# A change to a kernel

A Trainium2 kernel in raw Bass for eight cores. Each change is traced through the code before it is run; then its result is given, and at the end why.

## The inputs

From the reference program:

~~~python
D_MODEL = 2048
BATCH = 1
SEQ = 256
DEPTH = 1
DEC_BATCH = 8
DEC_SEQ = 4
PAST_LEN = 2048
PAGE_SIZE = 128
HEAD_DIM = 128
MLSTM_HEADS = 8
GDN_HEADS = 8
MLSTM_WIDTH = MLSTM_HEADS * HEAD_DIM
GDN_WIDTH = GDN_HEADS * HEAD_DIM
MIX_WIDTH = MLSTM_WIDTH + GDN_WIDTH
CONV_W = 4
N_META = 16
CHUNK = 64
D_FF = -(-8 * D_MODEL // (3 * 256)) * 256
EPS = 1e-6
IN_SIZES = (MLSTM_WIDTH,) * 4 + (MLSTM_HEADS,) * 2 + (GDN_WIDTH,) * 4 + (GDN_HEADS,) * 2
IN_COLS = sum(IN_SIZES)
kernel_name = "hymba_mlstm_gdn_decode_step"
_drawn_inputs = setup_inputs
def setup_inputs(seed: int = 0) -> dict:
    key = jax.random.key(seed)
    ks = jax.random.split(key, 32)
    f32 = jnp.float32
    nrm = lambda k, shape, s: jax.random.normal(k, shape, f32) * s
    gain = lambda k, shape: 1.0 + 0.05 * jax.random.normal(k, shape, f32)
    dt = jnp.exp(jax.random.uniform(ks[20], (DEPTH, GDN_HEADS), f32, np.log(1e-3), np.log(1e-1)))
    return {
        "x_prompt": nrm(ks[0], (BATCH, SEQ, D_MODEL), 1.0),
        "x_sample": nrm(ks[1], (DEC_BATCH, DEC_SEQ, D_MODEL), 1.0),
        "state_mlstm_C": nrm(ks[2], (DEPTH, DEC_BATCH, MLSTM_HEADS, HEAD_DIM, HEAD_DIM), 0.1),
        "state_mlstm_n": nrm(ks[3], (DEPTH, DEC_BATCH, MLSTM_HEADS, HEAD_DIM), 0.5),
        "state_mlstm_m": 2.0 + nrm(ks[4], (DEPTH, DEC_BATCH, MLSTM_HEADS), 1.0),
        "state_gdn_S": nrm(ks[5], (DEPTH, DEC_BATCH, GDN_HEADS, HEAD_DIM, HEAD_DIM), 0.05),
        "state_gdn_conv": nrm(ks[6], (DEPTH, DEC_BATCH, CONV_W - 1, 3 * GDN_WIDTH), 0.5),
        "meta_tokens": nrm(ks[7], (N_META, D_MODEL), 1.0),
        "norm_pre_mix": gain(ks[8], (DEPTH, D_MODEL)),
        "norm_post_mix": gain(ks[9], (DEPTH, D_MODEL)),
        "norm_pre_ffn": gain(ks[10], (DEPTH, D_MODEL)),
        "norm_post_ffn": gain(ks[11], (DEPTH, D_MODEL)),
        "w_in": nrm(ks[12], (DEPTH, D_MODEL, IN_COLS), D_MODEL ** -0.5),
        "mlstm_b_i": nrm(ks[13], (DEPTH, MLSTM_HEADS), 0.1),
        "mlstm_b_f": 3.0 + nrm(ks[14], (DEPTH, MLSTM_HEADS), 0.5),
        "mlstm_norm": gain(ks[15], (DEPTH, MLSTM_HEADS, HEAD_DIM)),
        "gdn_conv_w": nrm(ks[16], (DEPTH, CONV_W, 3 * GDN_WIDTH), CONV_W ** -0.5),
        "gdn_A_log": jnp.log(jax.random.uniform(ks[17], (DEPTH, GDN_HEADS), f32, 1.0, 16.0)),
        "gdn_dt_bias": jnp.log(jnp.expm1(dt)),
        "gdn_norm": gain(ks[18], (DEPTH, GDN_HEADS, HEAD_DIM)),
        "w_out": nrm(ks[19], (DEPTH, MIX_WIDTH, D_MODEL), MIX_WIDTH ** -0.5),
        "w_gate_up": nrm(ks[21], (DEPTH, D_MODEL, 2 * D_FF), D_MODEL ** -0.5),
        "w_down": nrm(ks[22], (DEPTH, D_FF, D_MODEL), D_FF ** -0.5),
    }
def setup_inputs(seed=0):
    import zlib
    import numpy as np
    out = dict(_drawn_inputs(seed))
    spreads = {}
    factors = {}
    for name, (base, spread) in spreads.items():
        noise = np.random.default_rng([zlib.crc32(name.encode()), seed]).standard_normal(out[name].shape)
        drawn = base * np.exp(spread * noise) if base else spread * noise
        out[name] = __import__('jax').numpy.asarray(drawn.astype(out[name].dtype))
    for name, factor in factors.items():
        out[name] = (out[name] * factor).astype(out[name].dtype)
    return out
~~~

## The kernel

This version passes the check below. Parts that the changes do not touch are left out, as marked.

~~~python
from contextlib import ExitStack
import numpy as np
import concourse.bass as bass
from concourse import mybir
F32 = mybir.dt.float32
F32R = mybir.dt.float32r
U8 = mybir.dt.uint8
ALU = mybir.AluOpType
ACT = mybir.ActivationFunctionType
CORES = 8
P = 128
D = 2048
KT = D // P
H = 8
# ... lines 15 to 18 left out
OWN = OWN_P + DEC
# ... lines 20 to 27 left out
LO = 64
# ... lines 29 to 55 left out
    return sum(n for _, _, n in extents(lv))
# ... lines 57 to 103 left out
class Steps:
    def __init__(self, sem, names):
        self.sem, self.names, self.done = sem, names.split(), 0
    def at(self, it, name):
        return it * len(self.names) + self.names.index(name) + 1
    def step(self, name):
        assert self.names[self.done % len(self.names)] == name, (name, self.names[self.done % len(self.names)])
        self.done += 1
        return self.sem, 1
def need(eng, *steps):
    for c, it, name in steps:
        if it >= 0:
            eng.wait_ge(c.sem, c.at(it, name))
U_OUT = 8 * H
U_FF = U_OUT + KT
# ... lines 119 to 122 left out
_at = FF_ORDER.index
# ... lines 124 to 128 left out
UNITS = U_FF + len(FF_ORDER)
OUT_ORDER = [x for h in range(H) for x in (h, H + h)]
T0, T3, GK, GV, MK, MV = 0, 3, 4, 5, 6, 7
DONE = [2, 4, 6, 8, 16, 24, 32, 40]
# ... lines 133 to 140 stand in the diff
    for u in range(UNITS):
        if u == U_OUT + early:
            turn = list(range(early, early + late)) + turn
            last += [U_OUT - 1] * late
# ... lines 145 to 153 left out
MIX_AT = U_FF + RAW_SLOTS + LATE_RAW
STATES_AT = (MIX_AT + 1, MIX_AT + 2)
RAW_PLACES = RAW_SLOTS + LATE_RAW + 1 + len(STATES_AT)
RAW_AT, RAW_BEFORE = places(RAW_SLOTS, LATE_RAW, (MIX_AT,) + STATES_AT)
RAW_USE = [RAW_AT[:u + 1].count(RAW_AT[u]) for u in range(UNITS)]
HI_AHEAD = HI_SLOTS
SPLIT = [u for u in range(UNITS) if is_split(u)]
HI_COUNT = {u: n + 1 for n, u in enumerate(SPLIT)}
# ... lines 162 to 167 stand in the diff
FIRST_ROUND = ["cols"] + ROUND
LAST_ROUND = [x + (x + 1) // 2 if isinstance(x, int) else x for x in ROUND]
ROUNDS = [FIRST_ROUND] + [ROUND] * (H - 2) + [LAST_ROUND]
def parts_before(order):
# ... lines 172 to 180 left out
def build_layer(nc, A, O):
    with ExitStack() as ctx:
        def sb(name, shape, dt=F32, c=ctx):
            return c.enter_context(nc.sbuf_tensor(name, shape, dt))
        def sem(name):
            return ctx.enter_context(nc.semaphore(name))
        raw_w = ExitStack()
        raw = [sb(f"raw{i}", [P, 2048], F32, raw_w) for i in range(RAW_SLOTS)]
# ... lines 189 to 198 left out
        x_own = sb("x_own", [P, KT, OWN], F32, late_w)
        late_w.close()
        ctx.enter_context(nc.sbuf_tensor("u_room", [P, max(KT * TU, (LATE_RAW - 1) * 2048 + KT * OWN)], F32))
        early = ExitStack()
        u_own = sb("u_own", [P, KT, LO + HQ], F32R, early)
        head_sel = sb("head_sel", [H, H, P], F32, early)
        early.close()
        raw.append(sb(f"raw{len(raw)}", [P, 2048], F32, early))
        early.close()
        wlo.append(sb(f"wlo{len(wlo)}", [P, 2048], F32R, early))
        early.close()
        ctx.enter_context(nc.sbuf_tensor("early_room", [P, KT * (LO + HQ) + H * P], F32))
        wg = ExitStack()
# ... lines 212 to 217 stand in the diff
        eps_c = sb("eps_c", [P, 2])
        convw = sb("convw", [P, TAPS * 3 * H])
        conv_in = sb("conv_in", [P, 3, H, HALO])
        conv_out = sb("conv_out", [P, 3, H, 2 * HALO])
# ... lines 222 to 237 left out
        def C(name, rows=P):
            a, b = CONST_AT[name]
            return cst[0:rows, a:b]
        ident, ones, mean = C("ident"), C("ones"), C("mean")
# ... lines 242 to 248 left out
        sq = m_("sq", [P, T + OWN])
# ... lines 250 to 263 left out
        osq, g_mix, gates_zo, g_gate = l_("osq", [P, OWN]), l_("g_mix", [P, OWN]), l_("gates_zo", [P, 2, OWN]), l_("g_gate", [P, OWN])
# ... lines 265 to 267 left out
        hm, hsq, m_mix = l_("hm", [P, P]), l_("hsq", [P, P]), l_("m_mix", [P, OWN])
# ... lines 269 to 279 left out
        x_t = sb("x_t", [P, KT, TU], F32, x_ctx)
        x_ctx.close()
        f_ctx = ExitStack()
        f_ = lambda name, shape, dt=F32: sb(name, shape, dt, f_ctx)
        y_rows = f_("y_rows", [LO + OWN, D])
        u2 = f_("u2", [P, KT, LO + OWN], F32R)
# ... lines 286 to 292 stand in the diff
        extra_w.close()
        wlo.append(sb(f"wlo{len(wlo)}", [P, 2048], F32R, f_ctx))
        f_ctx.close()
        raw += raw_states
# ... lines 297 to 304 left out
        psum = ctx.enter_context(nc.psum_tensor("psum", [P, 8, 512], F32))
        raw_in = [sem(f"raw_in{i}") for i in range(RAW_PLACES)]
        last_in = [sem(f"last_in{i}") for i in range(LAST_PARTS)]
        hi_done, lo_done, unit_done = sem("hi_done"), sem("lo_done"), sem("unit_done")
        x_in = [sem(f"x_in{i}") for i in range(4)]
        norms_in, const_in, small_in, joins_in, gates_in, states_in, x_own_in = (sem(n) for n in (
            "norms_in", "const_in", "small_in", "joins_in", "gates_in", "states_in", "x_own_in"))
        stored, states_out, y_stored, ffn_pads = sem("stored"), sem("states_out"), sem("y_stored"), sem("ffn_pads")
        a_pool = Steps(sem("a_pool"), "eps upad sq0 sq1 once zst zcs pads")
        a_act = Steps(sem("a_act"), "sq2 sq3 uo ln r rc0 rc1 ea abs exp ln1 bexp iexp em eg end wl kh")
        a_dve = Steps(sem("a_dve"), "xn0 xn1 xn2 xn3 ulo gates z0 z1 z2 z3 li0 li1 yf0 yf1 yf2 an lf lb sp lfv lgv bsc gsc c t8 mx ng msc rown it wlp wls ngg kh0 kh1 kh2 kh3"
                      + " gb gown egi nb bc mo joins cols")
        a_pe = Steps(sem("a_pe"), "gates ss rc sel cols")
        ev = Steps(sem("ev"), "t tqq tqs tqz tqm")
        kv = Steps(sem("kv"), "gk gv mk mv")
        n_pe = Steps(sem("n_pe"), "tq")
        n_pool = Steps(sem("n_pool"), "padq pad save saveq samp sampq")
        n_conv = Steps(sem("n_conv"), " ".join(f"c{c}{i}" for c in "qkv" for i in range(TAPS)))
        n_dve = Steps(sem("n_dve"), "kp ks qp qs vp vs")
        n_act = Steps(sem("n_act"), "k1 k2 k3 esq v1 v2 v3")
        lvs = range(1, LEVELS)
        g_pe = Steps(sem("g_pe"), names_in(ROUND, False))
        g_act = Steps(sem("g_act"), "ln rs decx deco z1 z2 z3 vb0 vb1 vb2 osq oln ors mixhi")
        g_dve = Steps(sem("g_dve"), "bct e0 e1 e2 eo kn qn qeg nat qkd u0 t0 p1 t1 u1 kh0 kh1 p2 t2 u2 kh2 kh3 p3 t3 u3 p4 t4 u4 gate p5 t5 u5 p6 u6"
                      " w0 s1 x1 w1 s2 x2 w2 ss sp omul omix mixlo")
        g_pool = Steps(sem("g_pool"), "ui")
# ... lines 331 to 344 stand in the diff
            return lo_done, LO_COUNT[u]
        def parts_of(u):
            w = LAST_W if u == UNITS - 1 else 2048
            return [(a, a + w) for a in range(0, 2048, w)]
        def arrival(u, n):
            return (last_in[n], 16) if u == UNITS - 1 else (raw_in[RAW_AT[u]], 16 * RAW_USE[u])
        def split_hi(act, u):
            if HI_BEFORE[u] >= 0:
                act.wait_ge(unit_done, HI_BEFORE[u] + 1)
            for n, (a, b) in enumerate(parts_of(u)):
                act.wait_ge(*arrival(u, n))
                act.activation(whi[HI_AT[u]][:, a:b], raw[RAW_AT[u]][:, a:b], ACT.Copy).then_inc(hi_done, 1)
        def split_lo(eng, u):
            for n, (a, b) in enumerate(parts_of(u)):
                eng.wait_ge(hi_done, HI_COUNT[u] + n)
                eng.tensor_tensor(wlo[RAW_AT[u]][:, a:b], raw[RAW_AT[u]][:, a:b], whi[HI_AT[u]][:, a:b].bitcast(F32),
                                  ALU.subtract).then_inc(lo_done, 1)
        def split_half(dve, u, half):
            dve.wait_ge(hi_done, HI_COUNT[u])
            at = slice(1024 * half, 1024 * half + 1024)
            ins = dve.tensor_tensor(wlo[RAW_AT[u]][:, at], raw[RAW_AT[u]][:, at], whi[HI_AT[u]][:, at].bitcast(F32), ALU.subtract)
            if half:
                ins.then_inc(lo_done, 1)
# ... lines 368 to 380 left out
        by8 = lambda t: t[:, :, :].rearrange("p (b k) t -> p b k t", b=2)
        banks8 = lambda b: psum[:, b:b + 2, 0:8 * OWN].rearrange("p b (k t) -> p b k t", k=8)
        weights8 = lambda n: norms[:, n * KT:n * KT + KT].rearrange("p (b k) -> p b k", b=2).unsqueeze(3).to_broadcast([P, 2, 8, OWN])
        each_tile = lambda t: t[:, :].unsqueeze(1).to_broadcast([P, KT, OWN])
# ... lines 385 to 388 left out
        def _(sp):
            for q in range(4):
                sp.dma_start(x_t[:, 4 * q:4 * q + 4, :], A["x_t"][:, 4 * q:4 * q + 4, :]).then_inc(x_in[q], 16)
            sp.dma_start(wg_raw[:, :, :], A["w_gates"]).then_inc(gates_in, 16)
            for u in range(UNITS):
                if u == 5:
                    sp.dma_start(states[:, :, :], A["states"]).then_inc(states_in, 16)
                if u == MIX_AT:
                    sp.wait_ge(ffn_pads, 1)
                if u in STATES_AT:
                    sp.wait_ge(states_out, 16 * 2 * H)
                if RAW_BEFORE[u] >= 0:
                    sp.wait_ge(unit_done, RAW_BEFORE[u] + 1)
                if u < U_OUT:
                    src = A["w_in"][u]
                elif u < U_FF:
                    src = A["w_out"][OUT_ORDER[u - U_OUT]]
                else:
                    kind, g, i = FF_ORDER[u - U_FF]
                    src = A["w_gate_up"][8 * g + i] if kind == "gu" else A["w_down"][4 * g + i]
                for n, (a, b) in enumerate(parts_of(u)):
                    sp.dma_start(raw[RAW_AT[u]][:, a:b], src[:, a:b]).then_inc(arrival(u, n)[0], 16)
                if u == 1:
                    for dst, name in ((convw, "convw"), (conv_in, "conv_in"), (head_sel, "head_sel"), (row_c, "scan"),
                                      (valid, "valid"), (bias8, "bias8"), (mp, "m_in")):
                        src = A[name]
                        sp.dma_start(dst[tuple(slice(None) for _ in src.shape)], src).then_inc(small_in, 16)
                if RAW_BEFORE[u] == U_OUT - 1 > RAW_BEFORE[u - 1]:
# ... lines 417 to 426 stand in the diff
            pool.memset(r_own[:, :], 0.0)
            pool.memset(eps_c[:, 1:2], 1.0).then_inc(*a_pool.step("eps"))
            pool.memset(u_own[:, :, HQ:LO].bitcast(F32), 0.0).then_inc(*a_pool.step("upad"))
            for q in (0, 1):
                need(pool, (a_dve, 0, f"xn{q}"))
                pool.tensor_tensor(four(x_t, q), four(x_t, q), four(x_t, q), ALU.mult).then_inc(*a_pool.step(f"sq{q}"))
            need(pool, (a_pe, 0, "ss"))
            pool.memset(mix[:, :, OWN:LO].bitcast(F32), 0.0).then_inc(*a_pool.step("once"))
# ... lines 435 to 439 left out
            def cached_rows(h):
                need(pool, (n_conv, h - 1, "cv3"))
                pool.wait_ge(small_in, 16 * SMALL)
                pool.tensor_copy(stage_q[:, HALO + OWN_P:2 * HALO + OWN_P], conv_in[:, 0, h, :]).then_inc(*n_pool.step("padq"))
                pool.tensor_copy(stage[:, :, SAMPLE_AT - HALO:SAMPLE_AT], conv_in[:, 1:3, h, :]).then_inc(*n_pool.step("pad"))
            def last_rows(h):
                need(pool, (kv, h, "gv"))
                pool.tensor_copy(conv_out[:, 1:3, h, 0:HALO], stage[:, :, NP:NP + HALO]).then_inc(*n_pool.step("save"))
                pool.tensor_copy(conv_out[:, 0, h, 0:HALO], stage_q[:, OWN_P:OWN_P + HALO]).then_inc(*n_pool.step("saveq"))
                pool.tensor_copy(conv_out[:, 1:3, h, HALO:], stage[:, :, STAGE_W - HALO:STAGE_W]).then_inc(*n_pool.step("samp"))
                pool.tensor_copy(conv_out[:, 0, h, HALO:], stage_q[:, HQ:HQ + HALO]).then_inc(*n_pool.step("sampq"))
            def identities(h):
                need(pool, (g_pe, h - 1, "w2"))
                pool.tensor_tensor(uinv[:, 0:T], C("ident3"), C("ident3"), ALU.mult).then_inc(*g_pool.step("ui"))
            def store_states(h):
                need(pool, (g_dve, h, "sp"), (m_dve, h, "cn"))
                pool.dma_start(O["states"][:, h, :], states[:, h, :]).then_inc(states_out, 16)
                pool.dma_start(O["p_states"][:, h, :], p_states[:, h, :]).then_inc(states_out, 16)
# ... lines 458 to 464 left out
            pool.dma_start(O["m"], m_out[:, :]).then_inc(stored, 16)
# ... lines 466 to 476 left out
            pool.memset(h_st[:, :, :, OWN:LO].bitcast(F32), 0.0).then_inc(ffn_pads, 1)
            need(pool, (n_pool, H - 1, "sampq"))
            pool.dma_start(O["conv"], conv_out[:, :, :, :]).then_inc(stored, 16)
        @block.scalar
        def _(act):
            act.add_instruction(mybir.InstLoadActFuncSet(name=nc.get_next_instruction_name(), act_func_set_id=EXP_LN_SET,
                                                         engine=mybir.EngineType.Activation))
            act.dma_start(norms[:, :], A["norms"]).then_inc(norms_in, 16)
            act.dma_start(cst[:, :], A["table"]).then_inc(const_in, 16)
            def runner(own, it):
                def s(name, out, in_, fn, *needs, dep=True, **kw):
                    need(act, *needs)
                    if dep and own.done:
                        act.wait_ge(own.sem, own.done)
                    act.activation(out, in_, fn, **kw).then_inc(*own.step(name))
# ... lines 492 to 504 left out
            def own_rows(h):
                act.wait_ge(unit_done, 8 * h + T3 + 1)
# ... lines 507 to 541 left out
            split_hi(act, 9)
            swish(0, "k")
            squares_kq(0)
            split_hi(act, 10)
            swish(0, "v")
            split_hi(act, 11)
            def filling(h):
                hi = lambda g, i: (lambda: split_hi(act, 8 * g + i))
                todo = []
                if h + 1 < H:
                    todo += [(6, hi(h + 2, 0)), (9, hi(h + 2, 1)), (21, hi(h + 2, 2)), (27, hi(h + 2, 3)), (DONE[T3], lambda: own_rows(h + 1)),
# ... lines 553 to 559 stand in the diff
                        todo.pop(0)[1]()
                return go
            for h in range(H):
                go = filling(h)
# ... lines 564 to 566 left out
                g("ln", sq[:, :], b4[:, 0:T + OWN], ACT.Ln, (g_pe, h, "ss"), bias=eps)
                g("rs", sq[:, :], sq[:, :], ACT.Exp, scale=-0.5)
                g("decx", dec[:, :], dec[:, :], ACT.Exp, (g_dve, h, "e2"), dep=False)
                g("deco", dec_own[:, :], dec_own[:, :], ACT.Exp, (g_dve, h, "eo"), dep=False)
# ... lines 571 to 583 left out
                m("v2", v_tok[0:OWN, 2, 0:P], b7[0:OWN, 2 * P:3 * P], ACT.Copy, dep=False)
                go(PARTS_BEFORE["m_num"])
                m("absd", den[0:OWN, :], b7[0:OWN, P:CN], ACT.Abs, (m_pe, h, "num"), (m_dve, h - 1, "mix"))
                go(PARTS_BEFORE["x1"])
                m("hsq", hsq[0:OWN, :], hm[0:OWN, :], ACT.Square, (m_dve, h, "h"), dep=False, accum_out=h_sum[0:OWN, :])
                m("ln", h_sum[0:OWN, :], h_sum[0:OWN, :], ACT.Ln, scale=1.0 / P, bias=eps_c[0:OWN, 0:1])
                m("rs", h_sum[0:OWN, :], h_sum[0:OWN, :], ACT.Exp, scale=-0.5)
                go(PARTS_BEFORE["o"])
                g("osq", osq[:, :], b4[:, P + OWN:P + 2 * OWN], ACT.Square, (g_pe, h, "o"), (g_dve, h - 1, "omul"), dep=False)
                go(PARTS_BEFORE["ms"])
                g("oln", osq[:, :], b4[:, P + 2 * OWN:P + 3 * OWN], ACT.Ln, (g_pe, h, "ms"), bias=eps)
                g("ors", osq[:, :], osq[:, :], ACT.Exp, scale=-0.5)
                go(PARTS_BEFORE["m_tro"] + 4)
                g("mixhi", mix[:, H + h, 0:OWN], g_mix[:, :], ACT.Copy, (g_dve, h, "omix"), dep=False)
                m("mixhi", mix[:, h, 0:OWN], m_mix[:, :], ACT.Copy, (m_dve, h, "mix"), dep=False)
                go(99)
            def half(t, n):
                return t[:, 8 * n:8 * n + 8, :]
            def squares_of_rows(s, rows_at, at, pe_steps):
# ... lines 603 to 626 stand in the diff
                if kind == "gu" and j == 7:
                    act.wait_ge(unit_done, u + 1)
                    s("g", gu_rows[:, 0, :], psum[0:LO + OWN, 0, :], ACT.Copy, (f_pe, g - 1, "sel"), (o_act, 0, "r2"), dep=False,
                      scale=r_ffn[0:LO + OWN, :])
                if u + HI_AHEAD < UNITS:
                    split_hi(act, u + HI_AHEAD)
                if i in HIDDEN_AT:
# ... lines 634 to 636 left out
                    s("e", fe[:, :, :], gt, ACT.Exp, (f_pe, gg, "sel"), (f_dve, gg - 1, "a"), scale=-1.0)
                    s("l", fe[:, :, :], fe[:, :, :], ACT.Ln, bias=one)
                    s("s", fe[:, :, :], fe[:, :, :], ACT.Exp, scale=-1.0)
                    if gg >= 2:
                        act.wait_ge(unit_done, down_done(gg - 2))
# ... lines 642 to 647 left out
        def _(pe):
            def mm(out, a, b, start=True, stop=True):
                return pe.matmul(out, a, b, start=start, stop=stop, skip_group_check=True)
            def all_tokens(out, w, k, start, stop):
                return pe.matmul(out, w, u_all[:, k, :], start=start, stop=stop)
            def own_tokens(bank, x, n, unit, at, start, stop):
                mm(psum[0:LO + n, bank, :], x[:, 0:LO + n], w_hi(unit, at, at + 512), start, False)
                return mm(psum[0:n, bank, :], x[:, 0:n], w_lo(unit, at, at + 512), False, stop)
            pe.wait_ge(const_in, 16)
            def squares(q):
# ... lines 658 to 669 left out
            squares(3).then_inc(*a_pe.step("ss"))
            def unit_part(h, part):
                i = next(i for i in range(8) if part < DONE[i])
                n, at = 8 * h + i, part - (DONE[i - 1] if i else 0)
                if i <= T3:
                    if at == 0:
                        pe.wait_ge(*lo_of(n))
# ... lines 677 to 681 left out
                    if at == 1:
                        ins.then_inc(unit_done, 1)
                    return
                bank = 0 if i in (GK, MK) else 1
                if at == 0:
                    pe.wait_ge(*arrival(n, 0))
                    need(pe, *{GK: [(kv, h - 1, "mk")], GV: [(kv, h - 1, "mv")], MK: [(kv, h, "gk")], MV: [(kv, h, "gv")]}[i])
                for k in (2 * at, 2 * at + 1):
                    ins = all_tokens(psum[:, bank, 0:TU], raw[RAW_AT[n]][:, k * P:k * P + P], k, k == 0, k == KT - 1)
                if at == 7:
                    ins.then_inc(unit_done, 1)
            def transpose_own(h):
                need(pe, (ev, h, "t"))
                for q in range(4):
                    ins = mm(psum[:, 2, q * HQ:q * HQ + HQ], q_rows[:, q * P:q * P + P], C("sel", LO + HQ))
                ins.then_inc(*n_pe.step("tq"))
# ... lines 698 to 709 stand in the diff
            for at in (0, LO):
                ins = mm(psum[at:at + HQ, 3, TU:TU + 1], r_all[0:1, TU - HQ:TU], ones[0:1, 0:1])
            ins.then_inc(*a_pe.step("rc"))
            need(pe, (a_dve, 0, "gates"), (a_act, 0, "rc1"))
            for q in range(4):
                ins = mm(psum[0:H, 3 + q, 0:TU], ident[0:4 * H, q * H:q * H + H], gates[:, :])
            ins.then_inc(*a_pe.step("sel"))
# ... lines 717 to 727 left out
            def round_steps(h):
# ... lines 729 to 733 left out
                def ss():
                    need(pe, (n_act, h, "esq"), (g_dve, h - 1, "omul"), (a_dve, 0, "cols"))
                    mm(b4[:, 0:T + OWN], ones, sq[:, :]).then_inc(*g_pe.step("ss"))
                def bc():
                    need(pe, (g_dve, h - 1, "w2"), (a_dve, 0, "egi"), (a_act, 0, "kh"))
                    pe.wait_ge(small_in, 16 * SMALL)
                    mm(b5[:, 0:B_W], head_sel[:, h, :], rows_b[:, :]).then_inc(*g_pe.step("bc"))
                def kk():
# ... lines 742 to 744 left out
                    mm(b4[0:OWN, T:T + OWN], kn[:, tokens(2)], qn[:, :]).then_inc(*g_pe.step("kk"))
# ... lines 746 to 783 left out
                def w0():
                    need(pe, (g_act, h, "vb2"), (g_dve, h, f"u{LEVELS - 1}"))
                    mm(b5[:, 0:P], uinv[:, 0:P], vb_tok[:, 0, :]).then_inc(*g_pe.step("w0"))
                def s1():
                    need(pe, (g_dve, h, "w0"))
                    mm(b6[:, 0:P], kh_tok[:, 0, :], wv[:, 0, :]).then_inc(*g_pe.step("s1"))
                def x1():
                    need(pe, (g_dve, h, "s1"))
                    mm(b4[:, 0:P], kn[:, P:2 * P], chunk[:, 0, :]).then_inc(*g_pe.step("x1"))
                def w1():
                    need(pe, (g_dve, h, "x1"))
                    mm(b5[:, P:2 * P], uinv[:, P:2 * P], vb_tok[:, 1, :]).then_inc(*g_pe.step("w1"))
                def s2():
                    need(pe, (g_dve, h, "w1"))
                    mm(b6[:, P:2 * P], kh_tok[:, 1, :], wv[:, 1, :]).then_inc(*g_pe.step("s2"))
                def x2():
# ... lines 800 to 802 left out
                    mm(b4[OWN_P:OWN, 0:P], kn[:, OWN0 + OWN_P:T], S_in).then_inc(*g_pe.step("x2"))
                def w2():
                    need(pe, (g_dve, h, "x2"))
                    mm(b5[0:OWN, 2 * P:3 * P], uinv[0:OWN, 2 * P:T], vb_tok[0:OWN, 2, :]).then_inc(*g_pe.step("w2"))
                def o():
                    need(pe, (g_dve, h, "w2"))
                    a = P + OWN
                    mm(b4[:, a:a + OWN], wv[0:OWN, 2, :], dec_own[0:OWN, :], True, False)
                    mm(b4[:, a:a + OWN_P], chunk[:, 1, :], qeg[:, 0:OWN_P], False, False)
                    mm(b4[:, a + OWN_P:a + OWN], S_in, qeg[:, OWN_P:OWN], False, True).then_inc(*g_pe.step("o"))
                def st():
                    mm(b6[:, 2 * P:3 * P], kh_tok[0:OWN, 2, :], wv[0:OWN, 2, :])
                    mm(b6[:, 3 * P:4 * P], kh_tok[0:OWN, 3, :], wv[0:OWN, 2, :]).then_inc(*g_pe.step("st"))
                def ms():
                    need(pe, (g_act, h, "osq"))
                    mm(b4[:, P + 2 * OWN:P + 3 * OWN], mean, osq[:, :]).then_inc(*g_pe.step("ms"))
# ... lines 819 to 833 left out
                def m_num():
# ... lines 835 to 838 left out
                    mm(b7[OWN_P:OWN, 0:CN], qi[:, :], states[:, h, 0:CN], False, True).then_inc(*m_pe.step("num"))
                def m_st():
# ... lines 841 to 843 left out
                    mm(b7[:, CN:2 * CN], kw[0:OWN, 3, :], v_tok[0:OWN, 2, :]).then_inc(*m_pe.step("st"))
# ... lines 845 to 847 left out
                steps = dict(cols=token_columns, ss=ss, bc=bc, kk=kk, trv=trv, trk=trk, w0=w0, s1=s1, x1=x1, w1=w1, s2=s2, x2=x2, w2=w2, o=o, st=st, ms=ms,
# ... lines 849 to 852 left out
            for h in range(H):
                last = h == H - 1
                steps, part = round_steps(h), 0
                for x in ROUNDS[h]:
                    if not isinstance(x, int):
                        steps[x]()
                        continue
                    for part in range(part, min(part + x, 4 * (KT - 2) if last else DONE[MV])):
                        if last:
                            out_part(part // 4, part % 4)
                        else:
                            if part == TQ_AT:
# ... lines 865 to 886 stand in the diff
                    for j in range(4):
                        ins = mm(psum[:, 2 + half, j * OWN:j * OWN + OWN], gu_rows[:, half, j * P:j * P + P], C("sel", LO + OWN)[:, 0:OWN])
                ins.then_inc(*f_pe.step("sel"))
            for i, (kind, g, j) in enumerate(FF_ORDER):
# ... lines 891 to 896 stand in the diff
                        k = 2 * j + kk
                        for half in range(2):
                            ins = own_tokens(half, u2[:, k, :], OWN, u, 1024 * kk + 512 * half, k == 0, k == KT - 1)
                else:
                    if j == 0:
                        need(pe, (f_dve, g, "lo"))
                    for n in range(4):
                        if n and u == UNITS - 1:
                            ins.then_inc(unit_done, 1)
                            lo, count = lo_of(u)
# ... lines 907 to 920 stand in the diff
            def runner(own, it):
                def s(name, op, *args, dep=True, **kw):
                    if dep and own.done:
                        dve.wait_ge(own.sem, own.done)
                    op(*args, **kw).then_inc(*own.step(name))
# ... lines 926 to 986 left out
            def take(h, i):
                dve.wait_ge(unit_done, 8 * h + i + 1)
# ... lines 989 to 1040 left out
            split_lo(dve, 11)
            take(0, MV)
            def filling(h):
                lo = lambda g, i, half: (lambda: split_half(dve, 8 * g + i, half))
                conv = lambda g, c, taps: (lambda: convolve(g, c, taps))
                todo = []
                if h + 1 < H:
                    todo += [(8, lo(h + 2, 0, 0)), (10, lo(h + 2, 0, 1)), (11, lo(h + 2, 1, 0)), (13, lo(h + 2, 1, 1)),
                             (22, lo(h + 2, 2, 0)), (24, lo(h + 2, 2, 1)), (31, lo(h + 2, 3, 0)), (34, lo(h + 2, 3, 1)),
                             (14, conv(h + 1, "q", range(TAPS))), (17, lambda: take(h + 1, GK)), (18, conv(h + 1, "k", (0, 1))),
                             (19, conv(h + 1, "k", (2, 3))), (23, lambda: silu(h + 1, "k")), (25, lambda: take(h + 1, GV)),
# ... lines 1052 to 1059 stand in the diff
                        todo.pop(0)[1]()
                return go
            for h in range(H):
                go, before = filling(h), parts_before(ROUNDS[h])
                b4, b5, b6, b7 = (psum[:, n, :] for n in (4, 5, 6, 7))
                g, m = runner(g_dve, h), runner(m_dve, h)
                PT, UT = 0, T // 2
                col = lambda t, q, rows=P: cols[0:rows, t, q, h:h + 1]
                kept = lambda k, n=OWN: bct[:, k:k + n]
                cap_own = lambda t: C("cap_own")[:, t * OWN:t * OWN + OWN]
                group = lambda n: C("group", OWN)[:, n:n + 1]
# ... lines 1071 to 1177 left out
                g("ss", stt, states[:, h, CN:CNS], states[:, h, CN:CNS], kept(K_EG + OWN - 1, 1), b6[:, 3 * P:4 * P], ALU.mult, ALU.add, dep=False)
                g("sp", stt, p_states[:, h, CN:CNS], chunk[:, 1, :], kept(K_EG + OWN_P - 1, 1), b6[:, 2 * P:3 * P], ALU.mult, ALU.add, dep=False)
                need(dve, (m_pe, h, "st"))
                m("cp", copy, p_states[:, h, 0:CN], b7[:, 0:CN], dep=False)
                m("cn", stt, states[:, h, 0:CN], states[:, h, 0:CN], kept(K_IN + DEC - 1, 1), b7[:, CN:2 * CN], ALU.mult, ALU.add, dep=False)
                go(before["ms"])
                need(dve, (g_act, h, "ors"))
                g("omul", stt, g_mix[:, :], b4[:, P + OWN:P + 2 * OWN], norms[:, 4 * KT + H + h:4 * KT + H + h + 1], osq[:, :], ALU.mult, ALU.mult, dep=False)
                g("omix", tt, g_mix[:, :], g_mix[:, :], g_gate[:, :], ALU.mult)
                need(dve, (m_pe, h, "tro"))
# ... lines 1188 to 1218 stand in the diff
                if kind == "gu" and j == 7:
                    dve.wait_ge(unit_done, u + 1)
                    need(dve, (f_pe, g - 1, "sel"))
                    need(dve, (o_act, 0, "r2"))
                    runner(f_dve, g)("u", ts, gu_rows[:, 1, :], psum[0:LO + OWN, 1, :], r_ffn[0:LO + OWN, :], None, ALU.mult, dep=False)
                if i in HIDDEN_AT:
# ... lines 1225 to 1228 left out
                    s("a", tt, fa[:, :, :], fe[:, :, :], by_j(2), ALU.mult)
                    s("h", tt, fh[:, :, :], fa[:, :, :], by_j(3), ALU.mult)
                    need(dve, (f_act, gg, "hi"))
                    s("lo", tt, h_st[:, gg % 2, :, LO:LO + OWN], fh[:, :, :], h_st[:, gg % 2, :, 0:OWN].bitcast(F32), ALU.subtract)
                if u + HI_AHEAD < UNITS:
                    split_lo(dve, u + HI_AHEAD)
            e = runner(e_dve, 0)
# ... lines 1236 to 1247 stand in the diff
def lay_out(inputs):
    g = lambda name: np.asarray(inputs[name])
    table, _, joins, scan, head_sel = constant_tables()
    w = g("w_in")[0]
# ... lines 1252 to 1291 left out
def put_together(results):
    y = [r["y_t"].transpose(1, 0, 2).reshape(D, OWN).T for r in results]
    C = lambda s: s[:, :, 0:P].transpose(1, 0, 2)
# ... lines 1295 to 1304 left out
def kernel(**inputs):
# ... lines 1306 to 1310 left out
    O = {name: nc.dram_tensor(f"out_{name}", shape, F32, kind="ExternalOutput").ap() for name, shape in OUTPUTS.items()}
# ... lines 1312 to 1314 left out
~~~

## The check

Each version is built for the chip and then run in the instruction-level simulator with its race detector on. The run must end, and the outputs must be finite and agree with the reference within bounds. A version can fail by a data race, a semaphore race, a deadlock, NaN or inf, wrong values, a read of memory that it has not written, or a refusal by the build. The simulator fills memory that was never written with NaN and refuses most reads of bytes that still belong to an earlier tile. The race detector takes semaphore waits and drains, with what follows from them, as order. Queue order serves between TensorE's matmuls and transposes, except in the row-tile case below; on another engine it does not order a compute instruction's write after an earlier compute instruction's read, whatever the distance. It also counts as data races, when nothing orders them, two engines on one PSUM bank and 32-partition quadrant, reads included; two matmuls from different row tiles of one tiling mode into one bank and quadrant; and two Pool instructions in which different Q7 cores both read or both write the same 16 partitions, the cores being counted from each operand's start partition. A wait on an engine's compute instruction covers its earlier compute instructions. Most reads of SBUF or PSUM bytes last written under another tensor's name are refused, padding included.

## Change 1, to the kernel above

~~~diff
--- before.py
+++ after.py
@@ -133,8 +133,9 @@
 TQ_AT = 10
 RAW_SLOTS, HI_SLOTS = 8, 4
 LATE_RAW = 3
+PLAIN_OUT = (5, 8, 11, 13)
 def is_split(u):
-    return u >= U_OUT or u % 8 <= T3
+    return u % 8 <= T3 if u < U_OUT else u - U_OUT not in PLAIN_OUT
 def places(early, late, extra=()):
     where, before, last = [], [], [-1] * early
     turn = list(range(early))
@@ -162,6 +163,7 @@
 HI_AT = {u: n % HI_SLOTS for n, u in enumerate(SPLIT)}
 HI_BEFORE = {u: SPLIT[n - HI_SLOTS] if n >= HI_SLOTS else -1 for n, u in enumerate(SPLIT)}
 LO_COUNT = HI_COUNT
+OUT_TURN = {u - U_OUT: 4 * (HI_BEFORE[u] - U_OUT) + 4 for u in range(U_OUT, U_FF + 2) if is_split(u) and HI_BEFORE[u] >= U_OUT}
 ROUND = ["bc", "ss", 2, "kk", "trk", 2, "p1", 1, "q1", 2, "p2", 1, "q2", 3, "p3", 1, "q3", "trv", "m_trk", "m_sc", 2,
          "p4", 1, "q4", 3, "p5", 1, "q5", "m_trv", 2, "p6", 1, "q6", "m_num", 2,
          "w0", 1, "s1", 1, "x1", 2, "w1", 1, "s2", 1, "x2", 2, "w2", 1, "o", "st", "m_st", 2, "ms", "m_tro", 99]
@@ -212,6 +214,7 @@
         wg_raw = sb("wg_raw", [P, KT, 4 * H], F32, wg)
         wg.close()
         mix = sb("mix", [P, KT, LO + OWN], F32R)
+        mix_plain = sb("mix_plain", [P, len(PLAIN_OUT), OWN])
         cst = sb("cst", [P, CONST_W])
         joins = sb("joins", [P, 2 * LEVELS, T // 2], U8)
         norms = sb("norms", [P, 4 * KT + 2 * H])
@@ -286,7 +289,7 @@
         h_st = f_("h_st", [P, 2, 4, LO + OWN], F32R)
         gu_rows = f_("gu_rows", [LO + OWN, 2, 512])
         x1, zw, zsq = f_("x1", [P, KT, OWN]), f_("zw", [P, KT, OWN]), f_("zsq", [P, KT, OWN])
-        zr, sums, sums2 = f_("zr", [P, OWN]), f_("sums", [P, OWN]), f_("sums2", [P, LO + OWN])
+        zr, sums, sums2 = f_("zr", [P, OWN]), f_("sums", [P, 2, OWN]), f_("sums2", [P, LO + OWN])
         fe, fa, fh = f_("fe", [P, 4, OWN]), f_("fa", [P, 4, OWN]), f_("fh", [P, 4, OWN])
         extra_w = ExitStack()
         raw.append(sb(f"raw{len(raw)}", [P, 2048], F32, extra_w))
@@ -331,14 +334,15 @@
         m_pe = Steps(sem("m_pe"), names_in(ROUND, True))
         m_act = Steps(sem("m_act"), "exp v01 v2 absd hsq ln rs mixhi")
         m_dve = Steps(sem("m_dve"), "e0 e1 e2 kw0 kw1 kw2 kw3 pm qi dmax drec h hr cp cn mix mixlo")
-        o_act = Steps(sem("o_act"), "rows0 rows2 sq0 sq1 ln r uhi sqx ln2 r2")
-        o_dve = Steps(sem("o_dve"), "rows1 rows3 sum zw zr x1 uw ulo sum2 sum3")
+        o_act = Steps(sem("o_act"), "rows0 rows2 sq0 sq1 ln r uhia uhib sqx ln2 r2")
+        o_dve = Steps(sem("o_dve"), "rows1 rows3 suma zwa sumb zwb zra xa uwa zrb xb uloa uwb ulob sum2 sum3")
+        o_bank = Steps(sem("o_bank"), "b0 b1 b2")
         o_pe = Steps(sem("o_pe"), "sel0 sel1 sel2 sel3 ss ss2")
         f_act = Steps(sem("f_act"), "g e l s hi")
         f_dve = Steps(sem("f_dve"), "u a h lo")
         f_pe = Steps(sem("f_pe"), "sel")
         e_act = Steps(sem("e_act"), "rows0 rows2 sq0 sq1 ln r")
-        e_dve = Steps(sem("e_dve"), "rows1 rows3 sum zw zr y")
+        e_dve = Steps(sem("e_dve"), "rows1 rows3 suma zwa sumb zwb zra ya zrb yb")
         e_pe = Steps(sem("e_pe"), "sel0 sel1 sel2 sel3 ss")
         block = ctx.enter_context(nc.Block())
         def lo_of(u):
@@ -417,10 +421,11 @@
                     sp.dma_start(x_own[:, :, :], A["x_own"]).then_inc(x_own_in, 16)
                 if u == 4:
                     sp.dma_start(join_masks[:, :, :], A["joins"]).then_inc(joins_in, 16)
-            need(sp, (e_dve, 0, "y"))
-            sp.dma_start(O["y_t"], zw[:, :, :]).then_inc(y_stored, 16)
+            for n, name in enumerate("ab"):
+                need(sp, (e_dve, 0, "y" + name))
+                sp.dma_start(O["y_t"][:, 8 * n:8 * n + 8, :], zw[:, 8 * n:8 * n + 8, :]).then_inc(y_stored, 16)
             sp.wait_ge(stored, 16 * 2)
-            sp.wait_ge(y_stored, 16)
+            sp.wait_ge(y_stored, 16 * 2)
         @block.gpsimd
         def _(pool):
             pool.memset(eps_c[:, 0:1], EPS)
@@ -553,7 +558,7 @@
                              (TQ_AT + 1, lambda: own_columns(h + 1)), (20, lambda: swish(h + 1, "k")), (24, lambda: squares_kq(h + 1)),
                              (28, lambda: swish(h + 1, "v"))]
                 else:
-                    todo += [(4 * x - 12, lambda x=x: split_hi(act, U_OUT + x)) for x in range(HI_AHEAD, KT + 2)]
+                    todo += [(OUT_TURN[x], lambda x=x: split_hi(act, U_OUT + x)) for x in OUT_TURN]
                 todo.sort(key=lambda x: x[0])
                 def go(n):
                     while todo and todo[0][0] <= n:
@@ -603,24 +608,26 @@
                 for n in (0, 2):
                     if rows_at:
                         act.wait_ge(unit_done, UNITS + n)
+                    else:
+                        need(act, (o_bank, 0, f"b{n}"))
                     s(f"rows{n}", y_rows[:, 512 * n:512 * n + 512], psum[0:LO + OWN, rows_at + n, :], ACT.Copy, dep=False)
                 for n in range(2):
                     s(f"sq{n}", half(zsq, n), psum[:, at + n, 0:8 * OWN].rearrange("p (k t) -> p k t", k=8), ACT.Square,
                       (pe_steps, 0, f"sel{2 * n + 1}"), dep=False)
             o = runner(o_act, 0)
-            act.wait_ge(unit_done, U_FF)
             need(act, (n_pool, H - 1, "sampq"))
             squares_of_rows(o, 0, 4, o_pe)
             o("ln", zr[:, :], psum[:, 6, 0:OWN], ACT.Ln, (o_pe, 0, "ss"), scale=1.0 / KT, bias=eps)
             o("r", zr[:, :], zr[:, :], ACT.Exp, scale=-0.5)
-            o("uhi", u2[:, :, 0:OWN], zw[:, :, :], ACT.Copy, (o_dve, 0, "uw"))
+            for n, half_name in enumerate("ab"):
+                o("uhi" + half_name, half(u2, n)[:, :, 0:OWN], half(zw, n), ACT.Copy, (o_dve, 0, "uw" + half_name), dep=False)
             o("sqx", zsq[:, :, :], x1[:, :, :], ACT.Square, dep=False)
             for u in range(U_FF - 2, U_FF):
                 split_hi(act, u + HI_AHEAD)
             for i, (kind, g, j) in enumerate(FF_ORDER):
                 u = U_FF + i
                 s = runner(f_act, g)
-                if i == 2:
+                if i == 5:
                     rows = slice(0, LO + OWN)
                     o("ln2", r_ffn[rows, :], psum[rows, 6, 0:1], ACT.Ln, (o_pe, 0, "ss2"), scale=1.0 / KT, bias=eps_c[rows, 0:1])
                     o("r2", r_ffn[rows, :], r_ffn[rows, :], ACT.Exp, scale=-0.5)
@@ -698,12 +705,17 @@
             def out_part(x, bank):
                 u = U_OUT + x
                 if bank == 0:
-                    pe.wait_ge(*lo_of(u))
+                    pe.wait_ge(*(lo_of(u) if is_split(u) else arrival(u, 0)))
                 h = x // 2
                 need(pe, (g_dve, h, "mixlo"), (m_dve, h, "mixlo"), (kv, H - 1, "mv"), (ev, H - 1, "tqm"), (a_pool, 0, "once"))
-                ins = own_tokens(bank, mix[:, OUT_ORDER[x], :], OWN, u, 512 * bank, x == 0, x == KT - 1)
+                if is_split(u):
+                    ins = own_tokens(bank, mix[:, OUT_ORDER[x], :], OWN, u, 512 * bank, x == 0, x == KT - 1)
+                else:
+                    ins = mm(psum[0:OWN, bank, :], mix_plain[:, PLAIN_OUT.index(x), :], raw[RAW_AT[u]][:, 512 * bank:512 * bank + 512], False, False)
                 if bank == 3:
                     ins.then_inc(unit_done, 1)
+                elif x == KT - 1:
+                    ins.then_inc(*o_bank.step(f"b{bank}"))
             for part in range(DONE[T0]):
                 unit_part(0, part)
             need(pe, (a_act, 0, "r"))
@@ -865,22 +877,25 @@
                                 transpose_own(h + 1)
                             unit_part(h + 1, part)
                         part += 1
-            for x in (KT - 2, KT - 1):
-                for bank in range(4):
+            def to_channels(n, bank, counter, act_rows, dve_rows):
+                need(pe, (dve_rows if n % 2 else act_rows, 0, f"rows{n}"))
+                for k in range(4 * n, 4 * n + 4):
+                    ins = mm(psum[:, bank + k // 8, (k % 8) * OWN:(k % 8) * OWN + OWN], y_rows[:, k * P:k * P + P], C("sel", LO + OWN)[:, 0:OWN])
+                ins.then_inc(*counter.step(f"sel{n}"))
+            def mean_square(bank, counter, dve_steps):
+                for half in "ab":
+                    need(pe, (dve_steps, 0, "sum" + half))
+                    ins = mm(psum[:, bank, 0:OWN], mean, sums[:, "ab".index(half), :], half == "a", half == "b")
+                ins.then_inc(*counter.step("ss"))
+            for bank in range(4):
+                for x in (KT - 2, KT - 1):
                     out_part(x, bank)
-            def to_channels(bank, counter, act_rows, dve_rows):
-                for n in range(4):
-                    need(pe, (dve_rows if n % 2 else act_rows, 0, f"rows{n}"))
-                    for k in range(4 * n, 4 * n + 4):
-                        ins = mm(psum[:, bank + k // 8, (k % 8) * OWN:(k % 8) * OWN + OWN], y_rows[:, k * P:k * P + P], C("sel", LO + OWN)[:, 0:OWN])
-                    ins.then_inc(*counter.step(f"sel{n}"))
-            def mean_square(bank, counter, name):
-                mm(psum[:, bank, 0:OWN], mean, sums[:, :]).then_inc(*counter.step(name))
-            to_channels(4, o_pe, o_act, o_dve)
-            need(pe, (o_dve, 0, "sum"))
-            mean_square(6, o_pe, "ss")
+                if bank >= 2:
+                    to_channels(bank - 2, 4, o_pe, o_act, o_dve)
+            for n in (2, 3):
+                to_channels(n, 4, o_pe, o_act, o_dve)
+            mean_square(6, o_pe, o_dve)
             pe.wait_ge(ffn_pads, 1)
-            need(pe, (o_dve, 0, "ulo"))
             def hidden(g):
                 need(pe, (f_act, g, "g"), (f_dve, g, "u"), (f_dve, g - 1, "h"))
                 for half in range(2):
@@ -891,6 +906,8 @@
                 u = U_FF + i
                 pe.wait_ge(*lo_of(u))
                 if kind == "gu":
+                    if g == 0 and j in (0, 4):
+                        need(pe, (o_dve, 0, "uloa" if j == 0 else "ulob"))
                     if j == 0:
                         need(pe, (f_act, g - 1, "g"), (f_dve, g - 1, "u"))
                     for kk in range(2):
@@ -907,14 +924,14 @@
                             pe.wait_ge(lo, count + n)
                         ins = own_tokens(4 + n, h_st[:, g % 2, j, :], OWN, u, 512 * n, g == 0 and j == 0, g == FG - 1 and j == 3)
                 ins.then_inc(unit_done, 1)
-                if i == 1:
+                if i == 4:
                     need(pe, (o_dve, 0, "sum3"))
                     mm(psum[0:LO + OWN, 6, 0:1], sums2[:, :], mean[:, 0:1]).then_inc(*o_pe.step("ss2"))
                 if i in HIDDEN_AFTER:
                     hidden(HIDDEN_AFTER[i])
-            to_channels(0, e_pe, e_act, e_dve)
-            need(pe, (e_dve, 0, "sum"))
-            mean_square(2, e_pe, "ss")
+            for n in range(4):
+                to_channels(n, 0, e_pe, e_act, e_dve)
+            mean_square(2, e_pe, e_dve)
         @block.vector
         def _(dve):
             copy, tt, ts, stt = dve.tensor_copy, dve.tensor_tensor, dve.tensor_scalar, dve.scalar_tensor_tensor
@@ -1052,8 +1069,8 @@
                              (26, conv(h + 1, "v", (0, 1))), (27, conv(h + 1, "v", (2, 3))), (30, lambda: silu(h + 1, "v")),
                              (33, lambda: take(h + 1, MK)), (99, lambda: take(h + 1, MV))]
                 else:
-                    todo += [(4 * x - 11 + 2 * half, lambda x=x, half=half: split_half(dve, U_OUT + x, half))
-                             for x in range(HI_AHEAD, KT + 2) for half in range(2)]
+                    todo += [(OUT_TURN[x] + 1 + 2 * half, lambda x=x, half=half: split_half(dve, U_OUT + x, half))
+                             for x in OUT_TURN if x < KT for half in range(2)]
                 todo.sort(key=lambda x: x[0])
                 def go(n):
                     while todo and todo[0][0] <= n:
@@ -1188,31 +1205,54 @@
                 m("mix", stt, m_mix[:, :], b7[:, TRO:TRO + OWN], norms[:, 4 * KT + h:4 * KT + h + 1], gates_zo[:, 1, :], ALU.mult, ALU.mult, dep=False)
                 go(before["m_tro"] + 4)
                 need(dve, (g_act, h, "mixhi"))
-                g("mixlo", tt, mix[:, H + h, LO:LO + OWN], g_mix[:, :], mix[:, H + h, 0:OWN].bitcast(F32), ALU.subtract, dep=False)
+                if 2 * h + 1 in PLAIN_OUT:
+                    g("mixlo", copy, mix_plain[:, PLAIN_OUT.index(2 * h + 1), :], g_mix[:, :], dep=False)
+                else:
+                    g("mixlo", tt, mix[:, H + h, LO:LO + OWN], g_mix[:, :], mix[:, H + h, 0:OWN].bitcast(F32), ALU.subtract, dep=False)
                 need(dve, (m_act, h, "mixhi"))
-                m("mixlo", tt, mix[:, h, LO:LO + OWN], m_mix[:, :], mix[:, h, 0:OWN].bitcast(F32), ALU.subtract, dep=False)
+                if 2 * h in PLAIN_OUT:
+                    m("mixlo", copy, mix_plain[:, PLAIN_OUT.index(2 * h), :], m_mix[:, :], dep=False)
+                else:
+                    m("mixlo", tt, mix[:, h, LO:LO + OWN], m_mix[:, :], mix[:, h, 0:OWN].bitcast(F32), ALU.subtract, dep=False)
                 go(99)
-            def sum_squares(s, name, out):
-                s(name, dve.tensor_reduce, out, zsq[:, :, :].rearrange("p k t -> p t k"), mybir.AxisListType.X, ALU.add, dep=False)
+            def half(t, n):
+                return t[:, 8 * n:8 * n + 8, :]
+            def sum_squares(s, name, out, squares):
+                s(name, dve.tensor_reduce, out, squares.rearrange("p k t -> p t k"), mybir.AxisListType.X, ALU.add, dep=False)
+            half_bank = lambda b: psum[:, b, 0:8 * OWN].rearrange("p (k t) -> p k t", k=8)
+            half_weights = lambda n, h: norms[:, n * KT + 8 * h:n * KT + 8 * h + 8].unsqueeze(2).to_broadcast([P, 8, OWN])
+            half_tile = lambda t: t[:, :].unsqueeze(1).to_broadcast([P, 8, OWN])
+            def squares_and_weights(s, steps, bank, weights):
+                for n, name in enumerate("ab"):
+                    need(dve, (steps, 0, f"sq{n}"))
+                    sum_squares(s, "sum" + name, sums[:, n, :], half(zsq, n))
+                    s("zw" + name, tt, half(zw, n), half_bank(bank + n), half_weights(weights, n), ALU.mult, dep=False)
             o = runner(o_dve, 0)
+            need(dve, (n_pool, H - 1, "sampq"))
+            split_half(dve, U_FF, 0)
+            need(dve, (o_bank, 0, "b1"))
+            o("rows1", copy, y_rows[:, 512:1024], psum[0:LO + OWN, 1, :], dep=False)
+            split_half(dve, U_FF, 1)
             dve.wait_ge(unit_done, U_FF)
-            need(dve, (n_pool, H - 1, "sampq"))
-            for n in (1, 3):
-                o(f"rows{n}", copy, y_rows[:, 512 * n:512 * n + 512], psum[0:LO + OWN, n, :], dep=False)
-            need(dve, (o_act, 0, "sq1"))
-            sum_squares(o, "sum", sums[:, :])
-            o("zw", tt, by8(zw), banks8(4), weights8(1), ALU.mult, dep=False)
+            o("rows3", copy, y_rows[:, 1536:2048], psum[0:LO + OWN, 3, :], dep=False)
+            squares_and_weights(o, o_act, 4, 1)
             need(dve, (o_act, 0, "r"))
-            o("zr", tt, zw[:, :, :], zw[:, :, :], each_tile(zr), ALU.mult)
             dve.wait_ge(x_own_in, 16)
-            o("x1", tt, x1[:, :, :], zw[:, :, :], x_own[:, :, :], ALU.add)
-            o("uw", tt, by8(zw), by8(x1), weights8(2), ALU.mult)
-            need(dve, (o_act, 0, "uhi"))
-            o("ulo", tt, u2[:, :, LO:LO + OWN], zw[:, :, :], u2[:, :, 0:OWN].bitcast(F32), ALU.subtract)
+            o("zra", tt, half(zw, 0), half(zw, 0), half_tile(zr), ALU.mult)
+            o("xa", tt, half(x1, 0), half(zw, 0), half(x_own, 0), ALU.add)
+            o("uwa", tt, half(zw, 0), half(x1, 0), half_weights(2, 0), ALU.mult)
+            o("zrb", tt, half(zw, 1), half(zw, 1), half_tile(zr), ALU.mult, dep=False)
+            o("xb", tt, half(x1, 1), half(zw, 1), half(x_own, 1), ALU.add)
+            need(dve, (o_act, 0, "uhia"))
+            o("uloa", tt, half(u2, 0)[:, :, LO:LO + OWN], half(zw, 0), half(u2, 0)[:, :, 0:OWN].bitcast(F32), ALU.subtract, dep=False)
+            o("uwb", tt, half(zw, 1), half(x1, 1), half_weights(2, 1), ALU.mult)
+            split_lo(dve, U_FF + 1)
+            need(dve, (o_act, 0, "uhib"))
+            o("ulob", tt, half(u2, 1)[:, :, LO:LO + OWN], half(zw, 1), half(u2, 1)[:, :, 0:OWN].bitcast(F32), ALU.subtract)
+            split_lo(dve, U_FF + 2)
             need(dve, (o_act, 0, "sqx"))
-            sum_squares(o, "sum2", sums2[:, 0:OWN])
-            sum_squares(o, "sum3", sums2[:, LO:LO + OWN])
-            split_lo(dve, U_FF + 2)
+            sum_squares(o, "sum2", sums2[:, 0:OWN], zsq[:, :, :])
+            o("sum3", copy, sums2[:, LO:LO + OWN], sums2[:, 0:OWN])
             split_lo(dve, U_FF + 3)
             for i, (kind, g, j) in enumerate(FF_ORDER):
                 u = U_FF + i
@@ -1236,12 +1276,11 @@
             for n in (1, 3):
                 dve.wait_ge(unit_done, UNITS + n)
                 e(f"rows{n}", copy, y_rows[:, 512 * n:512 * n + 512], psum[0:LO + OWN, 4 + n, :], dep=False)
-            need(dve, (e_act, 0, "sq1"))
-            sum_squares(e, "sum", sums[:, :])
-            e("zw", tt, by8(zw), banks8(0), weights8(3), ALU.mult)
+            squares_and_weights(e, e_act, 0, 3)
             need(dve, (e_act, 0, "r"))
-            e("zr", tt, zw[:, :, :], zw[:, :, :], each_tile(zr), ALU.mult)
-            e("y", tt, zw[:, :, :], zw[:, :, :], x1[:, :, :], ALU.add)
+            for n, name in enumerate("ab"):
+                e("zr" + name, tt, half(zw, n), half(zw, n), half_tile(zr), ALU.mult, dep=False)
+                e("y" + name, tt, half(zw, n), half(zw, n), half(x1, n), ALU.add)
 OUTPUTS = {"y_t": (P, KT, OWN), "states": (P, H, CNS), "p_states": (P, H, CNS), "conv": (P, 3, H, 2 * HALO), "m": (H, 2)}
 def by_tiles(w):
     return w.reshape(KT, P, w.shape[1]).transpose(1, 0, 2)
~~~

### Trace

1. The hunks in order.
- `PLAIN_OUT = (5, 8, 11, 13)` takes four w_out units out of `SPLIT`, which renumbers `HI_AT`, `HI_BEFORE` and `HI_COUNT`.
- `OUT_TURN` sets the part at which each split of the last round is issued.
- `mix_plain` is a new F32 tensor, and `sums` gains a second half.
- `o_act`, `o_dve` and `e_dve` get new step names, and `o_bank` is a new semaphore.
- The `y_t` store becomes two DMAs, and `y_stored` is waited at 32.
- ACT and DVE fillings of the last round use `OUT_TURN`.
- ACT loses its `unit_done` wait before `rows0`. It gains `o_bank` waits and a halved `uhi`, and `ln2` moves to i == 5.
- PE gets a plain branch in `out_part`, units 14 and 15 bank by bank, `to_channels` interleaved, a two-matmul mean, `uloa`/`ulob` waits, and `ss2` after i == 4.
- DVE writes `mix_plain` and halves the tail chains.

2. Split numbering. U_OUT = 64 and U_FF = 80. Split w_out units are x = 0,1,2,3,4,6,7,9,10,12,14,15, then FF 16,17. `HI_BEFORE` gives 4→0, 6→1, 7→2, 9→3, 10→4, 12→6, 14→7, 15→9, 16→10, 17→12. `OUT_TURN` is therefore 4, 8, 12, 16, 20, 28, 32, 40, 44, 52. Units 0..3 have predecessors 56..59, so they are left out of it. They are still issued in the h = 6 filling as `hi(8, 0..3)`. Every unit is issued once and in `HI_COUNT` order. FF 18 and 19 follow with predecessors 14 and 15, and 84 with 80.

3. Can the last round deadlock on the new turns? ACT waits for 4*before+4 parts, which is exactly its turn. PE needs the low half at part 4x: x=4 has turn 4 against part 16, x=6 8 against 24, x=9 16 against 36, x=12 28 against 48, x=15 40 against at least 56. The old rule was 4x-12, a slack of 12 everywhere; the new slack is 12 or more. DVE runs at turn+1 and turn+3, as before relative to ACT. FF 17 waits on x=12, inside the 56 parts that need no head-7 mix (13//2 = 6). No cycle arises.

4. Plain operand. x=5, 11, 13 are odd, so `OUT_ORDER` gives H+2, H+5, H+6, and the `g` branch `2 * h + 1 in PLAIN_OUT` writes indices 0, 2, 3. x=8 is even, h=4, and the `m` branch writes index 1. PE needs both `mixlo` steps of h = x//2 first, so `mix_plain` is written under its own name before being read. The DVE copy reads `g_mix` or `m_mix` after the ACT `mixhi` wait, which itself follows `omix` or `mix`; this also covers the DVE read after write that the DRAIN does not protect.

5. Plain weights. PE waits `arrival(u, 0)` at bank 0 and reads `raw` as F32, as the GK units do. The next DMA into that slot waits `unit_done` of this unit, incremented at bank 3. For x=5 the slot is 5, and its next user is unit 80. The arrival wait cannot meet a later increment, because that DMA is issued only after this unit.

6. Accumulation. The plain matmul writes `psum[0:OWN, bank, :]` with start False. The x=0 matmul with start True covered rows 0 to LO+OWN, so all the bits read by later adds are set; the Trainium skill's PSUM page says a matmul without `first_mm` adds where the bit is set. The full product lands in the low rows, and `sel` sums both row groups. N = 512 fp32 fits one bank. K is 128, so there is no row tile. The unwritten low `mix` rows of those four tiles are not read by this branch.

7. Bank-major ending. Order is (14,0),(15,0),(14,1),(15,1),(14,2),(15,2), sel0, (14,3),(15,3), sel1, sel2, sel3. `o_bank` steps come as b0, b1, b2, while `unit_done` rises for 14 and then 15. sel0 needs ACT `rows0`, which needs b0. sel1 needs DVE `rows1`, which needs b1 and the unit 80 split. That split's high half waits only on x=10. `sampq` has no printed dependence on the final units; its call site is left out.

8. Does `rows0` overwrite overlaid bytes too early without the `unit_done` wait? b0 covers all earlier PE instructions. The pending matmuls read `mix`, `whi`, `wlo`, `sel` and `y_rows`. `out_part(14, 0)` needed both head-7 `mixlo` steps, so DVE users of round buffers are complete, and those steps waited on ACT's `mixhi`. The Pool wait stays. DVE `rows1` has b1 and `sampq`. This closes on printed waits, except for overlay addresses that are left out.

9. Bank conflicts. ACT reads 0 and 2, DVE reads 1 and 3, PE writes later banks. sel0 and sel1 fill bank 4, sel2 and sel3 bank 5. ACT `sq0` waits sel1, `sq1` waits sel3. DVE `zwa` reads bank 4 after `sq0`; `zwb` reads bank 5 after `sq1`. ACT and DVE never share one unordered. Before `sel0`, DVE's `omul` read of bank 4 is covered by `mixlo`. Bank 6 gets `ss`, is read by `ln`, and is rewritten by ss2 only after `sum3`.

10. `o_dve` chain. `zra` waits `zwb` and all earlier; `xa`, then `uwa`, each wait. `zrb` has dep False, but `zra` already waited on `zwb`. `xb` waits on `zrb`, covering `uwa`. `uloa` has dep False and reads what that covered. `uwb` waits on `uloa` and before; `ulob` waits on `uwb` and ACT `uhib`. Issue order equals the sixteen names in `o_dve`.

11. ACT and DVE around FF start. DVE's `split_lo(U_FF + 2)` needs the ACT split issued after `sqx`. ACT reaches it with only `uwb` and unit 14 as needs, both earlier. `sqx` overwrites `zsq` after `uwb`, which follows `suma` and `sumb`. `sum2` waits `sqx`; `sum3` waits `sum2`.

12. FF start. Unit j reads k = 2j, 2j+1, so j = 0..3 uses the first half (`uloa`) and j = 4 needs `ulob`. ss2 is issued after i = 4 and ACT reads it at i = 5. By then ACT has issued splits up to 88, the last waiting on unit 84, whose increment precedes ss2. Its first use, `g` at j == 7, comes later.

13. Final phase. `zwa` has dep False now: earlier readers of `zw` are covered through `ulob`, PE and `unit_done`. Is `zra` with dep False a read of an unfinished `zwa`? ACT `r` follows PE `ss`, which needs `sumb`, and `sumb` is behind `zwa`; a wait covers earlier instructions. `zwb` is after `sumb`, but `ya` waits `own.done`, so `zrb` is safe. `yb` waits too. SP reads half 0 after `ya`, and DVE then writes only half 1. The first `y_stored` wait asks for both DMAs' 32.

14. Legality and space. Broadcast views are [P, 8, OWN], and each DVE op has at most one PSUM input. Growth is `mix_plain` plus one more OWN column block in `sums`, under 1 KiB per partition if OWN is about 38. The total cannot be formed.

15. Weighing: no fault was found. The riskiest new access is `zra` in the last phase, closed by `need(pe, (dve_steps, 0, "sum" + half))` together with the ACT `r` wait. Next is the early `rows0` write, closed by b0 and the `mixlo` needs. What remains is the hidden layout and the Pool order. The forecast is a pass.

Verdict before the run: it passes the check (chance of passing: 83 in 100).

### Result

The version passed the check. It also gave the right result on a Trainium2 chip.

## Why change 1 passed

A near version read memory that it had not written, or went out of bounds:

~~~text
RuntimeError: Attempt to read data for sbuf tensor mix (id: 39) accessed memory that's uninitialized
~~~

From that version to this one (the hunks that bear on the fault; 2 others are left out):

~~~diff
--- before.py
+++ after.py
@@ -601,7 +600,6 @@
                 g("ors", osq[:, :], osq[:, :], ACT.Exp, scale=-0.5)
                 go(PARTS_BEFORE["m_tro"] + 4)
-                mix_hi = lambda k: mix[:, k, 0:OWN] if plain_at(k) is None else mix_plain[:, plain_at(k), :]
-                g("mixhi", mix_hi(H + h), g_mix[:, :], ACT.Copy, (g_dve, h, "omix"), dep=False)
-                m("mixhi", mix_hi(h), m_mix[:, :], ACT.Copy, (m_dve, h, "mix"), dep=False)
+                g("mixhi", mix[:, H + h, 0:OWN], g_mix[:, :], ACT.Copy, (g_dve, h, "omix"), dep=False)
+                m("mixhi", mix[:, h, 0:OWN], m_mix[:, :], ACT.Copy, (m_dve, h, "mix"), dep=False)
                 go(99)
             def half(t, n):
@@ -1208,7 +1206,13 @@
                 go(before["m_tro"] + 4)
                 need(dve, (g_act, h, "mixhi"))
-                g("mixlo", tt, mix[:, H + h, LO:LO + OWN], g_mix[:, :], mix[:, H + h, 0:OWN].bitcast(F32), ALU.subtract, dep=False)
+                if 2 * h + 1 in PLAIN_OUT:
+                    g("mixlo", copy, mix_plain[:, PLAIN_OUT.index(2 * h + 1), :], g_mix[:, :], dep=False)
+                else:
+                    g("mixlo", tt, mix[:, H + h, LO:LO + OWN], g_mix[:, :], mix[:, H + h, 0:OWN].bitcast(F32), ALU.subtract, dep=False)
                 need(dve, (m_act, h, "mixhi"))
-                m("mixlo", tt, mix[:, h, LO:LO + OWN], m_mix[:, :], mix[:, h, 0:OWN].bitcast(F32), ALU.subtract, dep=False)
+                if 2 * h in PLAIN_OUT:
+                    m("mixlo", copy, mix_plain[:, PLAIN_OUT.index(2 * h), :], m_mix[:, :], dep=False)
+                else:
+                    m("mixlo", tt, mix[:, h, LO:LO + OWN], m_mix[:, :], mix[:, h, 0:OWN].bitcast(F32), ALU.subtract, dep=False)
                 go(99)
             def half(t, n):
~~~

The easiest place to break was the pairing of ACT's `mixhi` with DVE's `mixlo` for the four tiles in `PLAIN_OUT`.

In the near version ACT sent those tiles to `mix_plain` through `mix_hi(H + h)` and `mix_hi(h)`. DVE still computed the remainder for every tile, reading `mix[:, H + h, 0:OWN].bitcast(F32)` or `mix[:, h, 0:OWN].bitcast(F32)`. Nothing printed writes those columns for a plain tile, since `pool.memset(mix[:, :, OWN:LO]...)` fills only the gap. The message names `mix`, not an instruction. The reader is likely head 2's `g` step, the first plain tile (5 = 2 * 2 + 1).

Here ACT again writes `mix[:, H + h, 0:OWN]` and `mix[:, h, 0:OWN]` for every head, and DVE branches: `if 2 * h + 1 in PLAIN_OUT:` copies `g_mix`, and `if 2 * h in PLAIN_OUT:` copies `m_mix`. So each subtraction has a written operand. PE waits for both `mixlo` steps before reading `mix_plain`. The deciding rule is the checker's, seen in the message: most reads of SBUF that was never written are refused.

The two other hunks between the versions are not printed. The message names `mix`, and the lines shown account for it.

The trace in hindsight. The forecast was right. Step 4 did most: it tied each `mix_plain` copy to its branch and to PE's `mixlo` need. It did not ask who writes the `mix[..., 0:OWN]` operand of the remaining subtractions, where the near version broke.

Step 7 is false in "waits only on x=10": `split_hi` also runs `act.wait_ge(*arrival(u, n))`. Step 11 is false in "only `uwb` and unit 14 as needs": the arrival wait for unit 82 belongs there too.

The turns 4 to 52, the sixteen `o_dve` names and split 88 waiting on unit 84 recount correctly. Step 5's slots, step 7's Pool call site, step 8's overlays, step 12's order of the FF units (`FF_ORDER`) and step 14's OWN rested on left-out lines. The pass settles those doubts for the checker; the reported chip run gave the right result.

To carry over. When some tiles move from a high/low split to a plain copy, check for each such tile that every remaining reader of the high part still has a writer, and that the writer and the remainder step take the same branch or the high part stays written.
